# Token-pair interleaved fp16 layout for the expert one-hot (`hot1h`) that feeds the gate matmuls, with a doubled `iota16`

A Trainium2 kernel in raw Bass, reviewed for correctness before it was run.

## The reference

~~~python
import jax, jax.numpy as jnp
from jax import lax
import numpy as np
D_MODEL = 1024
BATCH = 1
SEQ = 256
DEPTH = 2
RET_HEADS = 8
RET_DK = 64
RET_DV = D_MODEL // RET_HEADS
RET_CHUNK = 128
RET_ROPE_BASE = 10000.0
ATT_HD = 64
ATT_HEADS = D_MODEL // ATT_HD
ATT_KV_HEADS = 4
WINDOW = 128
ATT_BLOCK = 128
ROPE_DIMS = ATT_HD // 4
ROPE_THETA = 500000.0
PEER_HEADS = 8
PEER_NKEYS = 128
PEER_EXPERTS = PEER_NKEYS * PEER_NKEYS
PEER_QDIM = 256
PEER_TOPK = 16
PEER_CHUNK = 128
EPS = 1e-6
NEG_INF = -1e30
kernel_name = "hybrid_retention_swa_peer_adaln"
def rmsnorm(x, g):
    xf = x.astype(jnp.float32)
    y = xf * lax.rsqrt(jnp.mean(xf * xf, axis=-1, keepdims=True) + EPS)
    return (y * g.astype(jnp.float32)).astype(x.dtype)
def rotary(t, positions, n_rot, base):
    half = n_rot // 2
    inv = jnp.power(base, -jnp.arange(half, dtype=jnp.float32) * (2.0 / n_rot))
    ang = positions.astype(jnp.float32)[..., None] * inv
    cos = jnp.cos(ang)[:, :, None, :].astype(t.dtype)
    sin = jnp.sin(ang)[:, :, None, :].astype(t.dtype)
    t1 = t[..., :half]
    t2 = t[..., half:n_rot]
    rot = jnp.concatenate([t1 * cos - t2 * sin, t2 * cos + t1 * sin], axis=-1)
    if n_rot == t.shape[-1]:
        return rot
    return jnp.concatenate([rot, t[..., n_rot:]], axis=-1)
def retention(q, k, v):
    B, S, H, dk = q.shape
    dv = v.shape[-1]
    C = RET_CHUNK
    N = S // C
    dt = q.dtype
    k = k * (dk ** -0.5)
    qc = q.reshape(B, N, C, H, dk)
    kc = k.reshape(B, N, C, H, dk)
    vc = v.reshape(B, N, C, H, dv)
    log_g = jnp.log(1.0 - jnp.power(2.0, -5.0 - jnp.arange(H, dtype=jnp.float32)))
    idx = jnp.arange(C, dtype=jnp.float32)
    diff = idx[:, None] - idx[None, :]
    decay = jnp.where(diff >= 0, jnp.exp(log_g[:, None, None] * jnp.maximum(diff, 0.0)), 0.0)
    scores = jnp.einsum('bnchd,bnmhd->bnhcm', qc, kc) * decay.astype(dt)
    inner = jnp.einsum('bnhcm,bnmhe->bnche', scores, vc)
    k_w = jnp.exp(log_g[:, None] * (C - 1.0 - idx)[None, :]).astype(dt)
    kv = jnp.einsum('bnmhd,bnmhe,hm->nbhde', kc, vc, k_w)
    chunk_decay = jnp.exp(log_g * C).astype(kv.dtype)[:, None, None]
    def step(state, kv_i):
        return state * chunk_decay + kv_i, state
    _, prev = lax.scan(step, jnp.zeros((B, H, dk, dv), kv.dtype), kv)
    q_w = jnp.exp(log_g[:, None] * (idx + 1.0)[None, :]).astype(dt)
    cross = jnp.einsum('bnchd,nbhde,hc->bnche', qc, prev, q_w)
    return (inner + cross).reshape(B, S, H, dv)
def head_groupnorm(o, g):
    B, S, H, dv = o.shape
    of = o.astype(jnp.float32)
    mu = jnp.mean(of, axis=-1, keepdims=True)
    var = jnp.mean(jnp.square(of - mu), axis=-1, keepdims=True)
    y = ((of - mu) * lax.rsqrt(var + EPS)).reshape(B, S, H * dv)
    return (y * g.astype(jnp.float32)).astype(o.dtype)
def sliding_window_attention(q, k, v, sinks):
    B, S, HQ, Dh = q.shape
    HKV = k.shape[2]
    G = HQ // HKV
    L = ATT_BLOCK
    N = S // L
    qb = (q * (Dh ** -0.5)).reshape(B, N, L, HKV, G, Dh)
    kb = k.reshape(B, N, L, HKV, Dh)
    vb = v.reshape(B, N, L, HKV, Dh)
    def with_prev(t):
        prev = jnp.concatenate([jnp.zeros_like(t[:, :1]), t[:, :-1]], axis=1)
        return jnp.concatenate([prev, t], axis=2)
    kk = with_prev(kb)
    vv = with_prev(vb)
    s = jnp.einsum('bnqhgd,bnkhd->bnhgqk', qb, kk).astype(jnp.float32)
    qi = jnp.arange(L)[:, None]
    ki = jnp.arange(2 * L)[None, :]
    rel = qi + L - ki
    kpos = jnp.arange(N)[:, None, None] * L - L + ki[None]
    valid = (rel >= 0)[None] & (rel < WINDOW)[None] & (kpos >= 0)
    s = jnp.where(valid[None, :, None, None], s, NEG_INF)
    sink = sinks.astype(jnp.float32).reshape(1, 1, HKV, G, 1, 1)
    m = jnp.maximum(jnp.max(s, axis=-1, keepdims=True), sink)
    p = jnp.exp(s - m)
    p = p / (jnp.sum(p, axis=-1, keepdims=True) + jnp.exp(sink - m))
    o = jnp.einsum('bnhgqk,bnkhd->bnqhgd', p.astype(v.dtype), vv)
    return o.reshape(B, S, HQ * Dh)
def token_mixer(h, positions, w_in, ret_gn_g, sinks, w_out):
    B, S, _ = h.shape
    widths = (RET_HEADS * RET_DK, RET_HEADS * RET_DK, RET_HEADS * RET_DV, RET_HEADS * RET_DV,
              ATT_HEADS * ATT_HD, ATT_KV_HEADS * ATT_HD, ATT_KV_HEADS * ATT_HD, D_MODEL, D_MODEL)
    cuts = [int(c) for c in np.cumsum(widths)[:-1]]
    proj = h @ w_in
    rq, rk, rv, rg, aq, ak, av, gate_a, gate_b = jnp.split(proj, cuts, axis=-1)
    rq = rotary(rq.reshape(B, S, RET_HEADS, RET_DK), positions, RET_DK, RET_ROPE_BASE)
    rk = rotary(rk.reshape(B, S, RET_HEADS, RET_DK), positions, RET_DK, RET_ROPE_BASE)
    ro = retention(rq, rk, rv.reshape(B, S, RET_HEADS, RET_DV))
    ya = head_groupnorm(ro, ret_gn_g) * jax.nn.silu(rg)
    aq = rotary(aq.reshape(B, S, ATT_HEADS, ATT_HD), positions, ROPE_DIMS, ROPE_THETA)
    ak = rotary(ak.reshape(B, S, ATT_KV_HEADS, ATT_HD), positions, ROPE_DIMS, ROPE_THETA)
    yb = sliding_window_attention(aq, ak, av.reshape(B, S, ATT_KV_HEADS, ATT_HD), sinks)
    merged = jax.nn.sigmoid(gate_a) * ya + jax.nn.sigmoid(gate_b) * yb
    return merged @ w_out
def peer(h, wq, k1, k2, u, v):
    B, S, D = h.shape
    H, K, half = PEER_HEADS, PEER_TOPK, PEER_QDIM // 2
    q = (h @ wq).reshape(B, S, H, PEER_QDIM)
    s1 = jnp.einsum('bshd,hnd->bshn', q[..., :half], k1).astype(jnp.float32)
    s2 = jnp.einsum('bshd,hnd->bshn', q[..., half:], k2).astype(jnp.float32)
    v1, i1 = lax.top_k(s1, K)
    v2, i2 = lax.top_k(s2, K)
    cand = (v1[..., :, None] + v2[..., None, :]).reshape(B, S, H, K * K)
    cand_idx = (i1[..., :, None] * PEER_NKEYS + i2[..., None, :]).reshape(B, S, H, K * K)
    top_s, pos = lax.top_k(cand, K)
    experts = jnp.take_along_axis(cand_idx, pos, axis=-1)
    gates = jax.nn.softmax(top_s, axis=-1).astype(h.dtype)
    n_chunk = (B * S) // PEER_CHUNK
    hx = h.reshape(n_chunk, PEER_CHUNK, D)
    ex = experts.reshape(n_chunk, PEER_CHUNK, H * K)
    gx = gates.reshape(n_chunk, PEER_CHUNK, H * K)
    def one_chunk(args):
        xc, ec, gc = args
        act = jax.nn.gelu(jnp.einsum('td,tkd->tk', xc, u[ec]), approximate=False)
        return jnp.einsum('tk,tkd->td', act * gc, v[ec])
    y = lax.map(one_chunk, (hx, ex, gx))
    return y.reshape(B, S, D)
def setup_inputs(seed: int = 0) -> dict:
    key = jax.random.key(seed)
    ks = jax.random.split(key, 18)
    D = D_MODEL
    in_w = 2 * RET_HEADS * RET_DK + 2 * RET_HEADS * RET_DV + ATT_HEADS * ATT_HD + 2 * ATT_KV_HEADS * ATT_HD + 2 * D
    nrm = jax.random.normal
    x = nrm(ks[0], (BATCH, SEQ, D), jnp.float32)
    c = nrm(ks[1], (BATCH, D), jnp.float32)
    positions = (jnp.arange(SEQ, dtype=jnp.int32)[None, :]
                 + jax.random.randint(ks[2], (BATCH, 1), 0, 1024, dtype=jnp.int32))
    ada_w = nrm(ks[3], (DEPTH, D, 6 * D), jnp.float32) * (0.2 * D ** -0.5)
    ada_b = nrm(ks[4], (DEPTH, 6 * D), jnp.float32) * 0.1
    norm1_g = 1.0 + 0.05 * nrm(ks[5], (DEPTH, D), jnp.float32)
    norm2_g = 1.0 + 0.05 * nrm(ks[6], (DEPTH, D), jnp.float32)
    w_in = nrm(ks[7], (DEPTH, D, in_w), jnp.float32) * D ** -0.5
    ret_gn_g = 1.0 + 0.05 * nrm(ks[8], (DEPTH, RET_HEADS * RET_DV), jnp.float32)
    sinks = 0.5 * nrm(ks[9], (DEPTH, ATT_HEADS), jnp.float32)
    w_out = nrm(ks[10], (DEPTH, D, D), jnp.float32) * D ** -0.5
    peer_wq = nrm(ks[11], (DEPTH, D, PEER_HEADS * PEER_QDIM), jnp.float32) * D ** -0.5
    peer_k1 = nrm(ks[12], (DEPTH, PEER_HEADS, PEER_NKEYS, PEER_QDIM // 2), jnp.float32) * (PEER_QDIM // 2) ** -0.5
    peer_k2 = nrm(ks[13], (DEPTH, PEER_HEADS, PEER_NKEYS, PEER_QDIM // 2), jnp.float32) * (PEER_QDIM // 2) ** -0.5
    peer_u = nrm(ks[14], (DEPTH, PEER_EXPERTS, D), jnp.float32) * D ** -0.5
    peer_v = nrm(ks[15], (DEPTH, PEER_EXPERTS, D), jnp.float32) * PEER_HEADS ** -0.5
    final_g = 1.0 + 0.05 * nrm(ks[16], (D,), jnp.float32)
    return {"x": x, "c": c, "positions": positions, "ada_w": ada_w, "ada_b": ada_b,
            "norm1_g": norm1_g, "norm2_g": norm2_g, "w_in": w_in, "ret_gn_g": ret_gn_g,
            "sinks": sinks, "w_out": w_out, "peer_wq": peer_wq, "peer_k1": peer_k1,
            "peer_k2": peer_k2, "peer_u": peer_u, "peer_v": peer_v, "final_g": final_g}
def reference(x, c, positions, ada_w, ada_b, norm1_g, norm2_g, w_in, ret_gn_g, sinks, w_out,
              peer_wq, peer_k1, peer_k2, peer_u, peer_v, final_g):
    cond = jax.nn.silu(c)
    for l in range(DEPTH):
        mod = cond @ ada_w[l] + ada_b[l]
        sh1, sc1, g1, sh2, sc2, g2 = jnp.split(mod, 6, axis=-1)
        h = rmsnorm(x, norm1_g[l]) * (1.0 + sc1[:, None]) + sh1[:, None]
        x = x + g1[:, None] * token_mixer(h, positions, w_in[l], ret_gn_g[l], sinks[l], w_out[l])
        h = rmsnorm(x, norm2_g[l]) * (1.0 + sc2[:, None]) + sh2[:, None]
        x = x + g2[:, None] * peer(h, peer_wq[l], peer_k1[l], peer_k2[l], peer_u[l], peer_v[l])
    return rmsnorm(x, final_g)
_drawn_inputs = setup_inputs
def setup_inputs(seed=0):
    import zlib
    import numpy as np
    out = dict(_drawn_inputs(seed))
    spreads = {}
    factors = {'norm1_g': 5.647, 'norm2_g': 5.557, 'ret_gn_g': 8.0, 'sinks': 32.762}
    for name, (base, spread) in spreads.items():
        noise = np.random.default_rng([zlib.crc32(name.encode()), seed]).standard_normal(out[name].shape)
        drawn = base * np.exp(spread * noise) if base else spread * noise
        out[name] = __import__('jax').numpy.asarray(drawn.astype(out[name].dtype))
    for name, factor in factors.items():
        out[name] = (out[name] * factor).astype(out[name].dtype)
    return out
~~~

## The kernel before

This version passed the check below.

Parts that the change does not touch are left out, as marked.

~~~python
from contextlib import ExitStack
import concourse.bass as bass
import concourse.mybir as mybir
import numpy as np
F32 = mybir.dt.float32
F32R = mybir.dt.float32r
F16 = mybir.dt.float16
I32 = mybir.dt.int32
U32 = mybir.dt.uint32
ALU = mybir.AluOpType
ACT = mybir.ActivationFunctionType
AX_X = mybir.AxisListType.X
ds = bass.ds
P = 128
D = 1024
SEQ = 256
DEPTH = 2
EPS = 1e-6
KC = D // P
TB = SEQ // P
RH, RDK, RDV = 8, 64, 128
AH, AKV, AHD = 16, 4, 64
ATT_SCALE = AHD ** -0.5
RSTD_FACTOR = -0.5 / D
LOW_AT = 4
PH, NKEYS, TOPK = 8, 128, 16
UNITS = TB * PH
REMOVED = -3.0e38
C_RQ, C_RK, C_RV, C_AQ, C_AK, C_AV, C_GB, C_GA, C_RG = 0, 4, 8, 16, 24, 26, 28, 36, 44
V_HALF = 512
N_WIN = 52
N_ROT = 9
GA_RAW = 41
N_WOUT, N_WQ, N_U, N_V = KC, 2 * PH, NKEYS, NKEYS
B_WIN = 0
B_WOUT = B_WIN + N_WIN
B_WQ = B_WOUT + N_WOUT
B_U = B_WQ + N_WQ
B_V = B_U + N_U
N_TOKEN = C_AQ - C_RV + C_GB - C_AV
E_WIN = N_WIN - N_TOKEN
E_WQ, E_U, E_ALL = E_WIN, E_WIN + N_WQ, E_WIN + N_WQ + N_U
N_BLOCKS = B_V + N_V
RING = 4
LONG = 16
N_MOD = 6 * KC
SH1, SC1, G1, SH2, SC2, G2 = range(0, N_MOD, KC)
MOD_FIRST = 2 * KC
MOD_GROUP = 4
MOD_V = G2
MOD_AT = (5, 7, 9, 11, 12, 13, 14, 16, 18, 19, 21, 23, 25, 27, 42, 43, 47, 49, 51, 52, 53, 54, 55, 56)
PE_GROUP = 2
MOD_WIN = MOD_V - MOD_FIRST
assert len(MOD_AT) == MOD_WIN
V_COPIES = 5
SWAPS = 4
BATCH = 8
N_GATE = SEQ // BATCH
POOL_TOK, ACT_TOK = 3, 4
GATE_SCALE = 1024.0
W_PJ = 0
W_DS = W_PJ + N_WIN * SEQ
DW = SEQ + P
W_PT0 = W_DS
W_HF = W_DS + RH * DW
W_SQ = W_HF + KC * SEQ
W_JUNK = W_SQ
W_ROT = W_SQ + 1024
W_DECAY = W_SQ + KC * SEQ
W_S0 = W_DECAY
W_PT1 = W_DECAY
W_TRIG = W_DECAY + RH * DW
W_MASK = W_TRIG + 4 * SEQ
W_VTOK = W_MASK + 2 * P
VW = D + AKV * AHD
W_S1 = W_VTOK + TB * VW
assert W_PT1 + AH * 2 * P == W_MASK and W_S1 + AH * 2 * P <= NKEYS * SEQ
W_QT = 0
W_KT = W_DECAY
W_SCORE = 28672
UNIT_BLOCKS = 5
Q_FIRST = 7
N_EARLY = N_WQ - Q_FIRST
N_U1 = UNIT_BLOCKS * UNITS - N_EARLY
TURN_AT = N_U1 + 2
G_FIRST = N_U1 + 5
FILL_AT = (N_U1 - 3, N_U1 - 2, N_U1 + 1, N_U1 + 2, N_U1 + 3)
M_PROD = N_U1 + 6
N_PROD = N_U - M_PROD
# ... lines 90 to 103 left out
K_ID, K_ONE, K_IOTA = 0, 128, 256
K_FR, K_FA, K_EPS = 384, 385, 386
K_ALL = 388
V_N1, V_N2, V_GN, V_FIN = 0, 16, 32, 48
V_ADAB = 56
V_SINK = V_ADAB + DEPTH * N_MOD
V_C = V_SINK + DEPTH * AH
V_ALL = V_C + KC
# ... lines 112 to 114 left out
MAGIC = 12582912.0
PI_SAFE = 3.1415925
# ... lines 117 to 120 left out
class Steps:
    def __init__(self, eng, sem):
        self.eng, self.sem, self.n, self.shift = eng, sem, 0, 0
    def done(self, ins):
        ins.then_inc(self.sem, 1)
        self.n += 1
# ... lines 127 to 129 left out
    def link(self, ins):
        self.done(ins)
        self.wait()
    def loop(self, count, per, body, first=0):
# ... lines 134 to 139 left out
def build(nc, x, c, positions, consts, decay, mask, vectors, ada, win, wout, wq, keys, u, v, out):
    ctx = ExitStack()
    with ctx:
        def sb(name, shape, dt=F32):
            return ctx.enter_context(nc.sbuf_tensor(name, shape, dt))
        def sem(name):
            return ctx.enter_context(nc.semaphore(name))
        big = sb("big", [P, NKEYS * SEQ])
        xT = sb("xT", [P, KC, SEQ])
        h_both = sb("h_both", [P, 2, KC, SEQ], F32R)
        h_hi, h_lo = h_both[:, 0], h_both[:, 1]
        raw = sb("raw", [P, RING, D])
        w_hi = sb("w_hi", [P, 2, D], F32R)
        w_lo = sb("w_lo", [P, 2, D], F32R)
        p_hi = sb("p_hi", [P, 2, SEQ], F32R)
        p_lo = sb("p_lo", [P, 2, SEQ], F32R)
        cond = sb("cond", [P, D])
        hot1 = sb("hot1", [P, 2, BATCH, NKEYS])
        hot2 = sb("hot2", [P, 2, BATCH, NKEYS])
        mod_ring1 = hot2[:].rearrange("p s b n -> p s (b n)")
        con = sb("con", [P, K_ALL])
        vec = sb("vec", [P, V_ALL])
        mod = sb("mod", [P, DEPTH, N_MOD])
        alpha = sb("alpha", [P, KC])
        rt = sb("rt", [P, 3, SEQ])
        mod_sum = sb("mod_sum", [P, 2 * MOD_GROUP])
        small = sb("small", [P, 2, 4, AH])
        moment = sb("moment", [P, 4, TB * RH])
        acted = sb("acted", [P, 2, SEQ])
        iota16 = sb("iota16", [P, NKEYS], F16)
        row16 = sb("row16", [P, SEQ], F16)
        neg = sb("neg", [P, N_GATE, ACT_TOK])
        cond_t = sb("cond_t", [P, KC])
        ps = ctx.enter_context(nc.psum_tensor("ps", [P, 8, 512], F32))
        trig_dram = nc.dram_tensor("trig_scratch", [P, 4 * SEQ], F32, kind="Internal").ap()
        ident, ones, iota = (con[:, a:a + P] for a in (K_ID, K_ONE, K_IOTA))
        eps = con[:, K_EPS:K_EPS + 1]
        def words(at, *shape):
            n = int(np.prod(shape))
            ap = big[:, at:at + n]
            if len(shape) == 1:
                return ap
            names = " ".join("abcd"[:len(shape)])
            return ap.rearrange(f"p ({names}) -> p {names}", **dict(zip("abcd", shape)))
        pj = words(W_PJ, N_WIN, SEQ)
        sq = words(W_SQ, KC, SEQ)
        hf = words(W_HF, KC, SEQ)
        decay_t = words(W_DECAY, RH, DW)
        trig = words(W_TRIG, 4, SEQ)
        mask_t = words(W_MASK, 2 * P)
        vtok = words(W_VTOK, TB, VW)
        s_att = (words(W_S0, AH, P), words(W_S1, AH, 2 * P))
        p_t = (words(W_PT0, AH, 1, P), words(W_PT1, AH, 2, P))
        ds_t = words(W_DS, RH, DW)
        junk = words(W_JUNK, P)
        ro_tok = words(W_HF, TB * RH, RDV)
        ro = words(W_PJ + C_RV * SEQ, RH, SEQ)
        mod_first = words(W_PJ, MOD_FIRST, D)
        qt = words(W_QT, 2 * PH, SEQ)
        kt = words(W_KT, 2 * PH, NKEYS)
        score = words(W_SCORE, UNITS, 2 * NKEYS)
        stage_w = hot2[:].rearrange("p s b n -> p (s b n)")
        res = hot1[:].rearrange("p s b n -> p (s b n)")[:, 0:3 * UNITS * TOPK].rearrange(
            "p (a u k) -> p a u k", a=3, u=UNITS)
        hot1h = hot1[:].rearrange("p s b n -> p (s b n)").bitcast(F16)[:, 0:2 * BATCH * NKEYS].rearrange(
            "p (s b n) -> p s b n", s=2, b=BATCH)
        hot2h = hot2[:].rearrange("p s b n -> p (s b n)").bitcast(F16).rearrange(
            "p (s b n c) -> p s b c n", s=2, b=BATCH, c=2)
        gate16 = rt[:, 2, :].bitcast(F16).rearrange("p (t c) -> p c t", c=2)
        acts = words(0, NKEYS, SEQ)
        rot_tmp = words(W_ROT, 2, 2, SEQ)
        rs = words(W_VTOK, 3, SEQ)
        tw = words(W_HF, 8, SEQ)
        sig = words(W_S1, D)
        turned_at = words(W_S1 + D, 2, SEQ)
        raw_in = [sem(f"raw_in{s}") for s in range(RING)]
        hi_ready, lo_ready, block_done, out_taken = map(sem, ("hi_ready", "lo_ready", "block_done", "out_taken"))
        small_in, vec_in, x_in, c_in, pos_in = map(sem, ("small_in", "vec_in", "x_in", "c_in", "pos_in"))
        act_step, vec_step, unit_step = map(sem, ("act_step", "vec_step", "unit_step"))
        sig_c, cond_ready, angles, trig_made, trig_out, trig_in = map(sem, (
            "sig_c", "cond_ready", "angles", "trig_made", "trig_out", "trig_in"))
        mod_in0 = [sem(f"mod_in0{s}") for s in range(MOD_FIRST)]
        scale_in = [sem(f"scale_in{g}") for g in range(MOD_FIRST // MOD_GROUP)]
        scale_made, cond_t_ready = sem("scale_made"), sem("cond_t_ready")
        mod_in1 = [sem(f"mod_in1{s}") for s in range(2)]
        mod_used = sem("mod_used")
        tables_in = sem("tables_in")
        keys_in = sem("keys_in")
        x_ready, sq_ready, ssq_ready, root_ready, scaled_x, hhi_ready, h_ready = map(sem, (
            "x_ready", "sq_ready", "ssq_ready", "root_ready", "scaled_x", "hhi_ready", "h_ready"))
# ... lines 230 to 242 left out
        shifted, exped, gates_ready, choice_turned, choices_ready = map(sem, (
            "shifted", "exped", "gates_ready", "choice_turned", "choices_ready"))
        hot1_ready, hot2_pool, hot2_act, hot2_dve, gate_mat, gate_used = map(sem, (
            "hot1_ready", "hot2_pool", "hot2_act", "hot2_dve", "gate_mat", "gate_used"))
        ones_ready, score_used, producted = map(sem, ("ones_ready", "score_used", "producted"))
        phi_ready, plo_ready = map(sem, ("phi_ready", "plo_ready"))
        y_done, y_copied, y_turned = map(sem, ("y_done", "y_copied", "y_turned"))
        result, stored = map(sem, ("result", "stored"))
        EV = E_ALL
        bank = lambda b: ps[:, b, :]
        E, M, Y = (0, 1), (2, 3), (4, 5, 6, 7)
        block = ctx.enter_context(nc.Block())
        @block.sync
        def _(sp):
# ... lines 257 to 300 left out
            for l in range(DEPTH):
                base = l * N_BLOCKS
                for q, (count, src) in enumerate(srcs):
# ... lines 304 to 351 left out
                    if q == 1:
                        sp.wait_ge(att_out, TB * (l + 1))
                        sp.dma_start(words(W_KT, 2 * PH * NKEYS), keys[l]).then_inc(keys_in, 16)
                    base += count
            for k in range(0, KC, 2):
# ... lines 357 to 377 left out
        def _(act):
# ... lines 379 to 420 left out
            for l in range(DEPTH):
# ... lines 422 to 553 left out
                def fill(g):
                    lo, hi = M_PROD + 4 * g, min(M_PROD + 4 * g + 4, N_U)
                    nc.scalar.copy(acts[:, lo:hi, :].rearrange("p m (h t) -> p (m h) t", h=2),
                                   ones.unsqueeze(1).broadcast_to([P, 2 * (hi - lo), P])).then_inc(ones_ready, 1)
                def hot(b):
                    if b >= 2:
                        act.wait_ge(gate_mat, l * N_GATE + b - 1)
                    for t in range(ACT_TOK):
                        o = hot2[:, b % 2, POOL_TOK + t, :]
                        col = b * BATCH + POOL_TOK + t
                        nc.scalar.activation(o, iota, ACT.Square, bias=rt[:, 1, col:col + 1], scale=-1.0).then_inc(act_step, 1)
                        st.n += 1
                    st.wait()
                    for t in range(ACT_TOK):
                        o = hot2[:, b % 2, POOL_TOK + t, :]
                        col = b * BATCH + POOL_TOK + t
                        last = nc.scalar.activation(o, o, ACT.Relu, bias=rt[:, 2, col:col + 1],
                                                    scale=neg[:, b, t:t + 1])
# ... lines 572 to 631 left out
            root(2 * DEPTH)
        @block.vector
        def _(dve):
            st = Steps(dve, vec_step)
            us = Steps(dve, unit_step)
            tt, ts, stt = nc.vector.tensor_tensor, nc.vector.tensor_scalar, nc.vector.scalar_tensor_tensor
            def low(n, j):
                dve.wait_ge(hi_ready, n + 1)
                tt(w_lo[:, j % 2, :], raw[:, j, :], w_hi[:, j % 2, :].bitcast(F32), ALU.subtract).then_inc(lo_ready, 1)
            mod_all = mod[:].rearrange("p l n -> p (l n)")
            def mod_block(s, uses):
                dve.wait_ge(mod_in1[s], uses)
                row = mod_ring1[:, s, :]
                nc.vector.tensor_tensor_reduce(row, row, cond[:], 1.0, 0.0, ALU.mult, ALU.add,
                                               mod_sum[:, s:s + 1]).then_inc(mod_used, 1)
            def mod_bias(n, used):
                dve.wait_ge(mod_used, used)
                st.link(tt(mod_all[:, ds(n, 2)], mod_sum[:, 0:2], vec[:, ds(V_ADAB + n, 2)], ALU.add))
            def angle(a, half):
                cosw, sinw, ang, turns = tw[:, 2 * a, :], tw[:, 2 * a + 1, :], tw[:, 4, :], tw[:, 5, :]
                if half == 0:
                    if a == 0:
                        dve.wait_ge(small_in, 16)
                        dve.wait_ge(pos_in, 16)
                        st.done(nc.vector.tensor_copy(iota16[:], iota))
                        st.link(nc.vector.tensor_copy(turned_at[:, 1, :], turned_at[:, 0, :].bitcast(I32)))
                    st.link(ts(ang, turned_at[:, 1, :], con[:, K_FR + a:K_FR + a + 1], None, ALU.mult))
                    st.link(ts(turns, ang, float(1 / (2 * np.pi)), MAGIC, ALU.mult, ALU.add))
                    st.link(ts(turns, turns, MAGIC, None, ALU.subtract))
                    for part in (TWO_PI_1, TWO_PI_2, TWO_PI_3):
                        st.link(stt(ang, turns, -part, ang, ALU.mult, ALU.add))
                else:
                    ts(sinw, ang, PI_SAFE, -PI_SAFE, ALU.min, ALU.max).then_inc(angles, 1)
                    dve.wait_ge(angles, 2 * a + 1)
                    st.link(ts(ang, ang, float(np.pi / 2), None, ALU.add))
                    st.link(ts(turns, ang, PI_SAFE, -2 * float(np.pi), ALU.is_gt, ALU.mult))
                    st.link(tt(ang, ang, turns, ALU.add))
                    ts(cosw, ang, PI_SAFE, -PI_SAFE, ALU.min, ALU.max).then_inc(angles, 1)
                    dve.wait_ge(angles, 2 * a + 2)
            dve.wait_ge(sig_c, 1)
            tt(cond[:], cond[:], sig, ALU.mult).then_inc(cond_ready, 1)
            dve.wait_ge(sig_c, 2)
            tt(cond_t[:], cond_t[:], vec[:, V_C:V_C + KC], ALU.mult).then_inc(cond_t_ready, 1)
            dve.wait_ge(cond_ready, 1)
            y0, ysq, rstd = rs[:, 0, :], rs[:, 1, :], rs[:, 2, :]
            def rstd_chain(q):
                ssq = bank(E[1])[:, 0:SEQ]
                dve.wait_ge(root_ready, q + 1)
                st.link(tt(ysq, y0, y0, ALU.mult))
                st.link(stt(ysq, ssq, D * EPS, ysq, ALU.add, ALU.mult))
                st.link(stt(rstd, ysq, -3.0 * D, y0, ALU.add, ALU.mult))
# ... lines 683 to 691 left out
            def first_mods(g):
# ... lines 693 to 695 left out
                for j in range(mine):
                    dve.wait_ge(mod_in0[MOD_GROUP * g + j], 16)
                    row = mod_first[:, MOD_GROUP * g + j, :]
                    nc.vector.tensor_tensor_reduce(row, row, cond[:], 1.0, 0.0, ALU.mult, ALU.add,
                                                   mod_sum[:, at + j:at + j + 1]).then_inc(mod_used, MOD_GROUP // mine)
                if g == 0:
                    dve.wait_ge(vec_in, 16)
                dve.wait_ge(mod_used, MOD_GROUP * (g + 1))
                for which, first in enumerate((SH1, SC1)):
                    n = first + 2 * g
                    made = mod_sum[:, at + 2 * which:at + 2 * which + 2]
                    if which and by_pe:
                        dve.wait_ge(scale_made, g - PE_GROUP + 1)
                        made = bank(4 + g - PE_GROUP)[:, 0:2]
                    st.link(tt(mod[:, 0, n:n + 2], made, vec[:, V_ADAB + n:V_ADAB + n + 2], ALU.add))
                gains(0, V_N1, SC1, 2 * g, 2 * g + 2)
            def norm(q, gain, sc, sh, n):
# ... lines 713 to 730 left out
            for l in range(DEPTH):
# ... lines 732 to 734 left out
                def rotate(g):
                    a = 0 if g < 4 else 2
                    c = 2 * g if g < 4 else C_AQ + 2 * (g - 4)
                    cosb = trig[:, a:a + 1, :].broadcast_to([P, 2, SEQ])
                    sinb = trig[:, a + 1:a + 2, :].broadcast_to([P, 2, SEQ])
                    x2 = pj[:, c:c + 2, :]
                    uses = (N_ROT + 1 - g % 2) // 2 * l + g // 2 + 1
                    if l == 0:
                        dve.wait_ge(trig_made, 1 if g < 4 else 2)
                    dve.wait_ge(swap_in[g % 2], 16 * SWAPS * uses)
                    st.done(tt(x2, x2, cosb, ALU.mult))
                    tt(rot_tmp[:, g % 2], rot_tmp[:, g % 2], sinb, ALU.mult).then_inc(sin_done, 1)
                    dve.wait_ge(sin_done, N_ROT * l + g + 1)
                    st.wait()
                    tt(x2, x2, rot_tmp[:, g % 2], ALU.add).then_inc(rotated, 1)
                def decayed(h):
                    if h == 0:
                        dve.wait_ge(tables_in, 32 * (l + 1))
                    dve.wait_ge(ret_scored, RH * l + h + 1)
                    tt(ds_t[:, h, :], bank(4 + h % 2)[:, 0:DW], decay_t[:, h, :], ALU.mult).then_inc(ret_decayed, 1)
                def centre(g):
                    dve.wait_ge(ret_copied, 4 * l + g + 1)
                    ts(moment[:, 1, 4 * g:4 * g + 4], moment[:, 0, 4 * g:4 * g + 4], -1.0 / RDV, None, ALU.mult
                       ).then_inc(gn_mean, 1)
                def norm_terms():
                    dve.wait_ge(gn_std, l + 1)
                    st.link(nc.vector.reciprocal(moment[:, 3, :], moment[:, 3, :]))
                    tt(moment[:, 0, :], moment[:, 1, :], moment[:, 3, :], ALU.mult).then_inc(gn_shift, 1)
                sink = vec[:, V_SINK + AH * l:V_SINK + AH * (l + 1)]
                def masked(b, j):
# ... lines 765 to 767 left out
                    for a, h in enumerate(score_heads(j)):
                        last = nc.vector.tensor_tensor_reduce(
                            s_att[b][:, h, 0:w], bank(4 + j % 2)[:, 2 * P * a:2 * P * a + w],
                            mask_t[:, 2 * P - w:2 * P], ATT_SCALE, sink[:, h:h + 1], ALU.add, ALU.max,
                            small[:, b, 0, h:h + 1])
                    last.then_inc(att_masked, 1)
                def shift(b):
                    sm = small[:, b]
                    dve.wait_ge(att_masked, 8 * (TB * l + b + 1))
                    st.done(ts(sm[:, 1, :], sm[:, 0, :], -1.0, None, ALU.mult))
                    tt(sm[:, 3, :], sink, sm[:, 0, :], ALU.subtract).then_inc(att_max, 1)
                def probs(b, g):
                    w = P * (b + 1)
# ... lines 781 to 795 left out
                def merge(g):
# ... lines 797 to 803 left out
                    if g == 0:
                        dve.wait_ge(att_taken, 4 * (l + 1))
                    tt(h2, h2, r2, ALU.add).then_inc(merged, 1)
                def merged_lo(g):
                    h2 = slice(2 * g, 2 * g + 2)
                    hi2, lo2 = (h_hi[:, h2, :], h_lo[:, h2, :]) if g else (p_hi[:], p_lo[:])
                    dve.wait_ge(mhi_ready, 4 * l + g + 1)
                    tt(lo2, hf[:, h2, :], hi2.bitcast(F32), ALU.subtract).then_inc(mlo_ready, 1)
                def mod_at(m):
                    if l == 0 and m in MOD_AT:
# ... lines 814 to 817 left out
                def add_wide(m):
                    at = [j for j in range(N_WIN) if wide(l, j)].index(m)
                    dve.wait_ge(wide_copied, at + 1)
                    tt(pj[:, m, :], pj[:, m, :], bank(E[m % 2])[:, 0:SEQ], ALU.add).then_inc(out_taken, 1)
                for m in range(N_WIN):
                    n = l * N_BLOCKS + m
# ... lines 824 to 883 left out
                sums = stage_w[:, 1728:1744]
                mx, mi, mr = nc.vector.max, nc.vector.max_index, nc.vector.match_replace
                def top8(val_, idx_, src, work):
                    us.wait()
                    us.done(mx(val_[:, 0:8], src))
                    us.wait()
                    us.done(mr(work, val_[:, 0:8], src, REMOVED))
                    us.done(mi(idx_[:, 0:8], val_[:, 0:8], src))
                def next8(val_, idx_, work):
                    us.wait()
                    us.done(mx(val_[:, 8:16], work))
                    us.wait()
                    us.done(mi(idx_[:, 8:16], val_[:, 8:16], work))
                def unit(at, j):
                    i, group = unit_at(at)
                    if j == 0:
                        dve.wait_ge(score_copied, 8 * l + group + 1)
                    if j < 2:
# ... lines 902 to 904 left out
                        else:
                            us.done(mx(val[:, 0, 0:8], side))
                            us.wait()
                            us.done(mr(s1[:, 0:P], val[:, 0, 0:8], side, REMOVED))
                            us.done(mi(idx[:, 0, 0:8], val[:, 0, 0:8], side))
                        next8(val[:, j, :], idx[:, j, :], s1[:, P * j:P * (j + 1)])
                    if j == 2:
                        us.wait()
                        us.done(nc.vector.tensor_copy(idf, idx))
                        us.done(tt(cand.rearrange("p (a b) -> p a b", a=TOPK),
                                   val[:, 0, :].unsqueeze(2).broadcast_to([P, TOPK, TOPK]),
                                   val[:, 1, :].unsqueeze(1).broadcast_to([P, TOPK, TOPK]), ALU.add))
                        top8(top, pos, cand, cand1)
                    if j == 3:
                        next8(top, pos, cand1)
                        us.wait()
                        us.done(ts(split[:, 0, :], pos, 4, None, ALU.logical_shift_right))
                        us.done(ts(split[:, 1, :], pos, TOPK - 1, None, ALU.bitwise_and))
                        us.done(nc.vector.tensor_copy(res[:, 2, i, :], top))
                        us.wait()
                        us.done(nc.vector.tensor_copy(splf, split))
                    if j == 4:
                        us.wait()
                        us.done(tt(pick, splf.unsqueeze(3).broadcast_to([P, 2, TOPK, TOPK]),
                                   iota[:, 0:TOPK].unsqueeze(1).unsqueeze(1).broadcast_to([P, 2, TOPK, TOPK]), ALU.is_equal))
                        us.wait()
                        us.done(tt(pick, pick, idf.unsqueeze(2).broadcast_to([P, 2, TOPK, TOPK]), ALU.mult))
                        us.wait()
                        us.done(nc.vector.tensor_reduce(res[:, 0:2, i, :], pick, AX_X, ALU.add))
                for m in range(1, N_WQ):
                    low(l * N_BLOCKS + B_WQ + m + 1, (B_WQ + m + 1) % RING)
                    if m >= Q_FIRST:
                        unit((m - Q_FIRST) // UNIT_BLOCKS, (m - Q_FIRST) % UNIT_BLOCKS)
                n0 = l * N_BLOCKS + B_U
                gt = res[:, 2, :, :]
                shift_w = s0.rearrange("p (a b) -> p a b", a=UNITS)
                def hot(b):
                    if b >= 2:
                        dve.wait_ge(gate_mat, l * N_GATE + b - 1)
                    if b == 0:
                        dve.wait_ge(choices_ready, 2 * (l + 1))
                    tt(hot1h[:, b % 2], row16[:, b * BATCH:(b + 1) * BATCH].unsqueeze(2).broadcast_to([P, BATCH, P]),
                       iota16[:].unsqueeze(1).broadcast_to([P, BATCH, P]), ALU.is_equal).then_inc(hot1_ready, 1)
                    for t in range(POOL_TOK + ACT_TOK, BATCH):
                        col = b * BATCH + t
                        last = ts(hot2[:, b % 2, t, :], iota, rt[:, 1, col:col + 1], rt[:, 2, col:col + 1],
                                  ALU.is_equal, ALU.mult)
                    last.then_inc(hot2_dve, 1)
                def weigh(b, products):
                    if b == 0:
                        dve.wait_ge(ones_ready, (l + 1) * ((N_PROD + 3) // 4))
                        dve.wait_ge(out_taken, l * EV + E_U + M_PROD)
                    else:
                        dve.wait_ge(gate_used, l * N_GATE + b)
                    dve.wait_ge(gate_mat, l * N_GATE + b + 1)
                    if products:
                        dve.wait_ge(producted, l * N_PROD + products)
                    a8 = acts[:, :, b * BATCH:(b + 1) * BATCH].rearrange("p i (h t) -> p i h t", h=2)
                    g8 = ps[:, 2 + 2 * (b % 2):4 + 2 * (b % 2), :].rearrange("p h (t i) -> p i h t", t=BATCH // 2)
                    tt(a8, a8, g8, ALU.mult).then_inc(gate_used, 1)
                def product(m, weighed):
                    dve.wait_ge(out_taken, l * EV + E_U + m + 1)
                    if weighed:
                        dve.wait_ge(gate_used, l * N_GATE + weighed)
                    tt(acts[:, m, :], acts[:, m, :], acted[:, m % 2, :], ALU.mult).then_inc(producted, 1)
                def low_p(m, s):
                    dve.wait_ge(phi_ready, l * N_V + m + 1)
                    tt(p_lo[:, s, :], acts[:, ds(m, 1), :].rearrange("p a t -> p (a t)"),
                       p_hi[:, s, :].bitcast(F32), ALU.subtract).then_inc(plo_ready, 1)
                weighed = products = 0
                for m in range(N_U):
# ... lines 976 to 978 left out
                    if m == N_U1 - 4:
                        us.wait()
                        nc.vector.tensor_copy(sums[:, 0:1], sums[:, 0:1]).then_inc(score_used, 1)
                    if m == N_U1 - 1:
                        us.wait()
                        us.link(tt(shift_w, gt, gt[:, :, 0:1].broadcast_to([P, UNITS, TOPK]), ALU.subtract))
                        nc.vector.tensor_copy(gt, shift_w).then_inc(shifted, 1)
                    if m == N_U1:
                        dve.wait_ge(exped, l + 1)
                        us.link(nc.vector.tensor_reduce(sums, gt, AX_X, ALU.add))
                        us.link(nc.vector.reciprocal(sums, sums))
                        tt(gt, gt, sums.unsqueeze(2).broadcast_to([P, UNITS, TOPK]), ALU.mult).then_inc(gates_ready, 1)
                    if m == TURN_AT + 1:
                        dve.wait_ge(choice_turned, l + 1)
                        turned_gate = bank(M[1])[:, 0:SEQ]
                        us.done(nc.vector.tensor_copy(row16[:], bank(M[0])[:, SEQ:2 * SEQ]))
                        nc.vector.tensor_copy(rt[:, 1, :], bank(M[0])[:, 0:SEQ]).then_inc(choices_ready, 1)
                        us.link(ts(gate16[:, 1, :], turned_gate, GATE_SCALE, None, ALU.mult))
                        us.link(stt(gate16[:, 0, :], turned_gate, GATE_SCALE, gate16[:, 1, :], ALU.mult, ALU.subtract))
                        ts(neg[:], rt[:, 2, :].rearrange("p (b t) -> p b t", t=BATCH)[:, :, POOL_TOK:POOL_TOK + ACT_TOK], -2.0, None,
                           ALU.mult).then_inc(choices_ready, 1)
                    if m > M_PROD:
# ... lines 1001 to 1041 left out
        def _(pe):
            mm, turn = nc.tensor.matmul, nc.tensor.transpose
            def project(n, e, j, both=False):
                s = j % 2
# ... lines 1046 to 1048 left out
                for k in range(KC):
                    w = w_hi[:, s, P * k:P * (k + 1)]
                    if both:
                        mm(bank(E[s]).rearrange("p (a t) -> p a t", a=2), w, h_both[:, :, k, :], start=(k == 0), stop=False,
                           skip_group_check=True)
                    else:
                        mm(o, w, h_hi[:, k, :], start=(k == 0), stop=False)
                        mm(o, w, h_lo[:, k, :], start=False, stop=False)
                pe.wait_ge(lo_ready, n + 1)
                for k in range(KC):
                    last = mm(o, w_lo[:, s, P * k:P * (k + 1)], h_hi[:, k, :], start=False, stop=(k == KC - 1),
                              skip_group_check=both)
                last.then_inc(block_done, 1)
            def first_scales(g):
# ... lines 1063 to 1065 left out
                for a in range(2):
                    for k in range(KC):
                        last = mm(bank(4 + g - PE_GROUP)[:, a:a + 1], mod_first[:, MOD_GROUP * g + 2 + a, P * k:P * (k + 1)],
                                  cond_t[:, k:k + 1], start=(k == 0), stop=(k == KC - 1))
                last.then_inc(scale_made, 1)
            def project_pair(q, n, e):
                o = [bank(E[s])[:, 0:SEQ] for s in range(2)]
                def with_hi(s, k):
                    mm(o[s], w_hi[:, s, P * k:P * (k + 1)], h_hi[:, k, :], start=(k == 0), stop=False)
                def with_lo(s, k):
                    return mm(o[s], w_hi[:, s, P * k:P * (k + 1)], h_lo[:, k, :], start=False, stop=(k == KC - 1))
# ... lines 1077 to 1116 left out
            for l in range(DEPTH):
# ... lines 1118 to 1190 left out
                def att_score(b, i):
# ... lines 1192 to 1198 left out
                    for j in range(2):
                        for a in range(2):
# ... lines 1201 to 1204 left out
                            ak = pj[r, C_AK + kv // 2, SEQ - 2 * P:w]
                            last = mm(bank(4 + a)[:, 2 * P * j:2 * P * j + w], aq, ak, start=True, stop=True)
                            if j:
                                last.then_inc(att_scored, 1)
# ... lines 1209 to 1219 left out
                def att_sum(b):
# ... lines 1221 to 1225 left out
                    for h in range(AH):
                        kv = h // (AH // AKV)
                        o = ps[AHD * (h % 2):AHD * (h % 2 + 1), (4 if b else 6) + h // 8, P * (h // 2 % 4):P * (h // 2 % 4 + 1)]
                        for kb in range(b + 1):
                            last = mm(o, vtok[:, kb, D + AHD * kv:D + AHD * (kv + 1)], p_t[b][:, h, kb, :],
                                      start=(kb == 0), stop=(kb == b))
                    last.then_inc(att_out, 1)
# ... lines 1233 to 1257 left out
                for k in range(N_WOUT):
# ... lines 1259 to 1263 left out
                    def part(m, which):
                        w = (w_hi, w_hi, w_lo)[which][:, s, P * m:P * (m + 1)]
                        hi, lo = (h_hi[:, k, :], h_lo[:, k, :]) if k >= 2 else (p_hi[:, k, :], p_lo[:, k, :])
                        return mm(bank(4 + m // 2)[:, SEQ * (m % 2):SEQ * (m % 2 + 1)], w, (hi, lo, hi)[which],
                                  start=begin and which == 0 and m % 2 == 0, stop=close and which == 2,
                                  skip_group_check=True)
# ... lines 1270 to 1289 left out
                def scores(pair):
# ... lines 1291 to 1293 left out
                    for g in (2 * pair, 2 * pair + 1):
                        if g >= 2:
                            pe.wait_ge(score_copied, 8 * l + g - 1)
                        for a in range(4):
                            h, side, t = 2 * pair + a // 2, a % 2, g % 2
                            last = mm(bank(M[g % 2])[:, P * a:P * (a + 1)], qt[:, 2 * h + side, P * t:P * (t + 1)],
                                      kt[:, 2 * h + side, :], start=True, stop=True)
                        last.then_inc(score_ready, 1)
                for m in range(2, N_WQ):
                    project(l * N_BLOCKS + B_WQ + m, l * EV + E_WQ + m, m % RING)
                    if m in (5, 9, 13):
                        scores((m - 5) // 4)
                for m in range(2):
                    project(l * N_BLOCKS + B_U + m, l * EV + E_U + m, m % RING)
                scores(3)
                stage(l, B_U, 2, N_U1 - 2)
                def gate(b):
                    if b >= 2:
                        pe.wait_ge(gate_used, l * N_GATE + b - 1)
                    pe.wait_ge(hot1_ready, l * N_GATE + b + 1)
                    pe.wait_ge(hot2_dve, l * N_GATE + b + 1)
                    pe.wait_ge(hot2_act, l * N_GATE + b + 1)
                    pe.wait_ge(hot2_pool, l * N_GATE + b + 1)
                    for h in range(2):
                        for t in range(BATCH // 2):
                            o = bank(2 + 2 * (b % 2) + h)[:, P * t:P * (t + 1)]
                            k = BATCH // 2 * h + t
                            for c in (1, 0):
                                last = mm(o, hot2h[:, b % 2, k, c, :], hot1h[:, b % 2, k, :], start=(c == 1), stop=(c == 0))
                    last.then_inc(gate_mat, 1)
                for m in range(N_U1, N_U):
                    project(l * N_BLOCKS + B_U + m, l * EV + E_U + m, m % RING)
                    if m == TURN_AT:
                        pe.wait_ge(gates_ready, l + 1)
                        pe.wait_ge(score_copied, 8 * (l + 1))
                        for a in range(3):
                            for t in range(TB):
                                o = bank(M[a // 2])[:, SEQ * (a % 2) + P * t:SEQ * (a % 2) + P * (t + 1)]
                                last = turn(o, res[:, a, PH * t:PH * (t + 1), :].rearrange("p a k -> p (a k)"), ident)
                        last.then_inc(choice_turned, 1)
                    for b in range(N_GATE):
                        if gate_after(b) == m:
                            if b == 0:
                                pe.wait_ge(choices_ready, 2 * (l + 1))
                            gate(b)
                def part(s, t, f, which, begin, close):
                    pp, vv = ((p_hi, w_hi), (p_lo, w_hi), (p_hi, w_lo))[which]
                    return mm(bank(Y[2 * t + f]), pp[:, s, P * t:P * (t + 1)], vv[:, s, 512 * f:512 * (f + 1)],
                              start=begin, stop=close, skip_group_check=True)
                def outputs(i, blocks, first=False):
                    for j in range(blocks):
                        m = RING * i + j
                        n = l * N_BLOCKS + B_V + m
# ... lines 1347 to 1406 left out
def kernel(x, c, positions, ada_w, ada_b, norm1_g, norm2_g, w_in, ret_gn_g, sinks, w_out,
# ... lines 1408 to 1432 left out
    keys = np.stack([arr["peer_k1"], arr["peer_k2"]], axis=2)
    u5 = arr["peer_u"].reshape(DEPTH, NKEYS, NKEYS, KC, P)
    vec = np.concatenate([
        cols(arr["norm1_g"]), cols(arr["norm2_g"]), cols(arr["ret_gn_g"]), cols(arr["final_g"]), cols(arr["ada_b"]),
        np.broadcast_to(arr["sinks"].reshape(1, -1), (P, DEPTH * AH)), cols(arr["c"])], axis=1)
    ada = arr["ada_w"].transpose(0, 2, 1).reshape(DEPTH, N_MOD, P, D).copy()
    by_pe = slice(SC1 + 2 * PE_GROUP, SC1 + KC)
# ... lines 1440 to 1455 left out
    for name, a in ins.items():
        a = np.ascontiguousarray(a)
        arrays[f"in_{name}"] = a
        args.append(nc.dram_tensor(f"in_{name}", a.shape, mybir.dt.from_np(a.dtype), kind="ExternalInput").ap())
    out = nc.dram_tensor("out", (P, KC, SEQ), F32, kind="ExternalOutput").ap()
# ... lines 1461 to 1465 left out
~~~

## The change

The first one-hot of every gate batch is an fp16 `is_equal` on VectorE between a token's row index and an iota. The old operand broadcast `row16` along the innermost dimension with step 0, which excludes the packed two-per-cycle mode. The change interleaves tokens in pairs and stores each iota value twice, so both inputs and the output have an innermost run of two adjacent fp16 elements. The gate matmul then picks one token's one-hot out of its pair as a moving operand with a step of two elements.

~~~diff
--- before.py
+++ after.py
@@ -165,9 +165,9 @@
         mod_sum = sb("mod_sum", [P, 2 * MOD_GROUP])
         small = sb("small", [P, 2, 4, AH])
         moment = sb("moment", [P, 4, TB * RH])
         acted = sb("acted", [P, 2, SEQ])
-        iota16 = sb("iota16", [P, NKEYS], F16)
+        iota16 = sb("iota16", [P, NKEYS, 2], F16)
         row16 = sb("row16", [P, SEQ], F16)
         neg = sb("neg", [P, N_GATE, ACT_TOK])
         cond_t = sb("cond_t", [P, KC])
         ps = ctx.enter_context(nc.psum_tensor("ps", [P, 8, 512], F32))
@@ -201,9 +201,9 @@
         stage_w = hot2[:].rearrange("p s b n -> p (s b n)")
         res = hot1[:].rearrange("p s b n -> p (s b n)")[:, 0:3 * UNITS * TOPK].rearrange(
             "p (a u k) -> p a u k", a=3, u=UNITS)
         hot1h = hot1[:].rearrange("p s b n -> p (s b n)").bitcast(F16)[:, 0:2 * BATCH * NKEYS].rearrange(
-            "p (s b n) -> p s b n", s=2, b=BATCH)
+            "p (s b n c) -> p s b n c", s=2, b=BATCH // 2, c=2)
         hot2h = hot2[:].rearrange("p s b n -> p (s b n)").bitcast(F16).rearrange(
             "p (s b n c) -> p s b c n", s=2, b=BATCH, c=2)
         gate16 = rt[:, 2, :].bitcast(F16).rearrange("p (t c) -> p c t", c=2)
         acts = words(0, NKEYS, SEQ)
@@ -652,9 +652,9 @@
                 if half == 0:
                     if a == 0:
                         dve.wait_ge(small_in, 16)
                         dve.wait_ge(pos_in, 16)
-                        st.done(nc.vector.tensor_copy(iota16[:], iota))
+                        st.done(nc.vector.tensor_copy(iota16[:], iota.unsqueeze(2).broadcast_to([P, NKEYS, 2])))
                         st.link(nc.vector.tensor_copy(turned_at[:, 1, :], turned_at[:, 0, :].bitcast(I32)))
                     st.link(ts(ang, turned_at[:, 1, :], con[:, K_FR + a:K_FR + a + 1], None, ALU.mult))
                     st.link(ts(turns, ang, float(1 / (2 * np.pi)), MAGIC, ALU.mult, ALU.add))
                     st.link(ts(turns, turns, MAGIC, None, ALU.subtract))
@@ -942,10 +942,11 @@
                     if b >= 2:
                         dve.wait_ge(gate_mat, l * N_GATE + b - 1)
                     if b == 0:
                         dve.wait_ge(choices_ready, 2 * (l + 1))
-                    tt(hot1h[:, b % 2], row16[:, b * BATCH:(b + 1) * BATCH].unsqueeze(2).broadcast_to([P, BATCH, P]),
-                       iota16[:].unsqueeze(1).broadcast_to([P, BATCH, P]), ALU.is_equal).then_inc(hot1_ready, 1)
+                    pairs = row16[:, b * BATCH:(b + 1) * BATCH].rearrange("p (t c) -> p t c", c=2)
+                    tt(hot1h[:, b % 2], pairs.unsqueeze(2).broadcast_to([P, BATCH // 2, P, 2]),
+                       iota16[:].unsqueeze(1).broadcast_to([P, BATCH // 2, P, 2]), ALU.is_equal).then_inc(hot1_ready, 1)
                     for t in range(POOL_TOK + ACT_TOK, BATCH):
                         col = b * BATCH + t
                         last = ts(hot2[:, b % 2, t, :], iota, rt[:, 1, col:col + 1], rt[:, 2, col:col + 1],
                                   ALU.is_equal, ALU.mult)
@@ -1318,9 +1319,9 @@
                         for t in range(BATCH // 2):
                             o = bank(2 + 2 * (b % 2) + h)[:, P * t:P * (t + 1)]
                             k = BATCH // 2 * h + t
                             for c in (1, 0):
-                                last = mm(o, hot2h[:, b % 2, k, c, :], hot1h[:, b % 2, k, :], start=(c == 1), stop=(c == 0))
+                                last = mm(o, hot2h[:, b % 2, k, c, :], hot1h[:, b % 2, k // 2, :, k % 2], start=(c == 1), stop=(c == 0))
                     last.then_inc(gate_mat, 1)
                 for m in range(N_U1, N_U):
                     project(l * N_BLOCKS + B_U + m, l * EV + E_U + m, m % RING)
                     if m == TURN_AT:
~~~

## The check

The check is the build for the chip, then a run in the instruction-level simulator with its race detector on. The run must end, and the outputs must be finite and agree with the reference within bounds. The ways it can end:

A. it passes
B. a data race: two accesses to the same memory (SBUF, PSUM or DRAM) that nothing orders, a PSUM bank conflict among them
C. a semaphore race: a wait that different increments can meet, or an increment or clear that is not ordered with a wait and can change what the wait sees
D. deadlock or hang: instructions wait on each other for ever, whether the build finds the cycle, the simulator stops, or the run times out
E. NaN or inf turns up in an output or on the way
F. wrong values: finite, but they differ from the reference by more than the check allows
G. a read of memory that was never written or still holds another tile's data, or an access out of bounds
H. the build refuses the kernel: no space, an operand or instruction that the hardware rules do not allow, or a check of the builder such as low-precision accumulation
I. the chip stops the program with an error

## The review, before the run

**Index mapping (highest risk).** `pairs` is `row16[:, b*BATCH:(b+1)*BATCH].rearrange("p (t c) -> p t c", c=2)`, so pair t, member c is batch token 2t+c. The output `hot1h[:, b % 2]` has shape [P, 4, 128, 2] in order (pair, n, c).

The matmul reads `hot1h[:, b % 2, k // 2, :, k % 2]` with k = 4h+t, which is token 2(k//2)+k%2 = k. The stationary side still uses `hot2h[:, b % 2, k, c, :]`, so both operands name the same token. The output column `P * t` in bank `2 + 2*(b%2) + h` is unchanged, so `g8` in `weigh` still fits.

**Name clash on c.** In `gate`, c is the hi/lo half of `hot2h`. The parity in `hot1h` is `k % 2`. The two are not mixed.

**Sizes.** The view covers 2·8·128 = 2048 fp16. With s=2, b=4, c=2, n comes out as 128. Slot stride is 4·128·2 = 1024 fp16, the same bytes per slot as before. Each `tt` writes all 1024 elements, so no matmul reads an unwritten one.

**Broadcasts.** `pairs.unsqueeze(2)` is [P,4,1,2], with free steps 2, 0, 1. `iota16[:].unsqueeze(1)` is [P,1,128,2], with steps 0, 2, 1. Both broadcast to [P,4,128,2]. That is three free dimensions. The unchanged `idf.unsqueeze(2).broadcast_to([P, 2, TOPK, TOPK])` in `unit` already gives `tt` three that cannot merge, so the rank is accepted.

**iota16.** The copy reads `iota.unsqueeze(2).broadcast_to([P, NKEYS, 2])` and writes [P,128,2]. Every position n holds n twice. Values 0..127 are exact in fp16. Its `st.done` is followed by `st.link`, which waits for both increments, long before `hot(0)`. The remaining doubt is another use of `iota16` in omitted lines. The visible ACT and DVE builders of `hot2` use the fp32 `iota`.

**row16.** It is written with `us.done`, and the following `us.link` waits for it. `hot(0)` also waits for `choices_ready` at 2(l+1). Unchanged.

**Reuse of hot1h slots.** `hot(b)` for b ≥ 2 waits for `gate_mat` ≥ 32l+b−1, which means gate b−2 of this layer is finished. PE waits for `hot1_ready` ≥ 32l+b+1. There is still one `hot1_ready` increment per batch and one `gate_mat` increment per gate, so all counts hold over 32 batches and two layers.

**Overlap with res.** `res` occupies words 0–767 of `hot1`, and the slots occupy words 0–511 and 512–1023, as before. The transposes of `res` are ordered by `choice_turned` before `choices_ready`. The footprint of both slots is unchanged, so no new overlap arises.

**Moving operand.** It is fp16 with a step of 2 elements and starts at offset 0 or 2 bytes. The Trainium skill's SBUF page requires starts only at a multiple of the element size. The stationary `hot2h` already has this stride and offset.

**SBUF space.** `iota16` grows by 256 bytes per partition. The visible tensors come to 222,960 bytes before the change and 223,216 after, against 229,376 active. The old total already exceeds the skill's usual 208 KiB usable figure, so this passing kernel must have a smaller descriptor reserve. An exact miss by 256 bytes is possible but unlikely.

**PSUM and numerics.** Banks, start/stop flags and the c=1 then c=0 order are untouched. The one-hot values are still exact 0 and 1, so the products and sums are identical.

Least trusted place: the strided `hot1h` read in `gate` together with its pair layout. It checks out for k = 0..7.

Chances: A 92%, B 1%, C 1%, D 0.5%, E 0.5%, F 2%, G 0.5%, H 2%, I 0.5%.

Forecast: A.

## The result

The version passed the check. It also gave the right result on a Trainium2 chip.

## Which parts matter

Each of these was run through the same check:

- the change without its part at lines 169 to 169 (from `iota16 = sb("iota16", [P, NKEYS], F16)`) of the kernel before: was refused by the build ("AssertionError: tensor_copy free size mismatch: AP[0] has 128 elements per partition, AP[1] has 256 elements per partition /   line 1462, in kernel: build(nc, *args, out) /   line 633, in build: @block.vector")
- the change without its part at lines 946 to 947 (from `tt(hot1h[:, b % 2], row16[:, b * BATCH:(b + 1) * BATCH].unsqueeze(2).b`) of the kernel before: was refused by the build ("ValueError: Cannot broadcast to fewer dimensions /   line 1461, in kernel: build(nc, *args, out) /   line 633, in build: @block.vector")
- the change without its part at lines 1322 to 1322 (from `last = mm(o, hot2h[:, b % 2, k, c, :], hot1h[:, b % 2, k, :], start=(c`) of the kernel before: was refused by the build ("AssertionError: matmul output free dimension mismatch: expected 256 (rhs free dimension), but got 128 /   line 1462, in kernel: build(nc, *args, out) /   line 1042, in build: @block.tensor")

## Why

The riskiest place is the token order, because a wrong order would still have legal shapes. `pairs` comes from `rearrange("p (t c) -> p t c", c=2)`, so element (t, c) of a batch is token 2t+c. The matmul reads `hot1h[:, b % 2, k // 2, :, k % 2]`.

For k = 0..7 the pair indices are 0,0,1,1,2,2,3,3 and the members are 0,1,0,1,0,1,0,1. Each k therefore gets its own token back. The stationary side, `hot2h[:, b % 2, k, c, :]`, names token k too. The letter c there is the high or low half of the gate value and has nothing to do with the parity.

A slip such as `k % 4` with `k // 4` would keep 128 free elements and give tokens 0,2,4,6,1,3,5,7. It would put the wrong row index against a gate, and the shape checks below would not see it (not run).

The second place is the value under each comparison. `iota.unsqueeze(2).broadcast_to([P, NKEYS, 2])` puts n in both elements of pair n, and the `tt` broadcasts that over the four pairs. The row index of token 2t+c is broadcast over n, so output element (t, n, c) is 1 exactly when token 2t+c has row n. Integers up to 127 are exact in fp16, and the outputs are 0 and 1. The products in the gate sum are therefore those of the earlier version.

The third place is reuse. The slot size is 4·128·2 = 1024 fp16 elements before and after, so both slots cover the same bytes. In trip b ≥ 2, `dve.wait_ge(gate_mat, l * N_GATE + b - 1)` means that gates 0 to b−2 of that layer are finished, and gate b−2 is the last reader of slot b % 2. PE waits for `hot1_ready` at `l * N_GATE + b + 1`, and each batch still makes one increment. The change moves no semaphore.

The overlay with `res` is unchanged as well. The turns that read it finish before `choice_turned` is raised. VectorE waits for that before it makes the two `choices_ready` increments that `hot(0)` needs.

The three runs with a part left out show that none of these three parts can be left out alone:

- With the old `iota16`, the build refuses the copy: "AP[0] has 128 elements per partition, AP[1] has 256 elements per partition".
- With the old `tt`, it refuses with "Cannot broadcast to fewer dimensions".
- With the old matmul operand, it refuses with "expected 256 (rhs free dimension), but got 128".

A half-made version of any of these three kinds cannot reach the simulator. The runs say nothing of a consistent but permuted layout. The index count and the passing output comparison close that.

The build also settled space. The visible tensors grow by 256 bytes per partition, from 222,960 to 223,216, and they were accepted.

Two things are not settled. No timing is shown, so whether the `tt` now runs two elements per cycle is unknown. Nor is it shown whether the two-element step of the moving operand costs anything in the matmul.

## On a chip

The kernel gave the right result on a Trainium2 chip, so for that run correctness does not rest on the simulator alone. The Trainium skill (SBUF page) requires only element-size alignment of an operand's start, but for engine reads of SBUF its measurements, bf16 at 2 bytes past a 4-byte boundary included, list VectorE and GpSimd and not TensorE; for the odd members of `hot1h` the evidence here is therefore the chip run itself. Speed is left open, since nothing shown times either version.

## The review in hindsight

The forecast was right. The deciding step was the index count "which is token 2(k//2)+k%2 = k", set against the unchanged `hot2h` index. It closed a fault that matching shapes would have hidden.

Keeping the two meanings of c apart was also useful, since the loop variable `c` and the rearrange letter could be confused. The slot size in bytes was worked out rather than assumed, which, with the review's recount of the waits and increments, let the old reuse argument stand.

The space question was left at "possible but unlikely", because the builder's reserve cannot be read from the printed lines. The sum of 223,216 bytes was as far as reading could go, and the build accepted it. The possible further use of `iota16` in lines left out was likewise stated as open. No real flaw shows.

## What to carry to other kernels

When a buffer's layout is interleaved, write down the logical index that the writer stores and the one that the reader fetches, and enumerate them for one full batch. In the three runs here, leaving a part out made shapes disagree and the build refused it, but a permutation with equal shapes has no such guard. Before relying on the old reuse waits, check that each slot still covers the same bytes, that the same engines write and read it in the same order, and that no wait or increment moved.
